# A change to a kernel

A Trainium2 kernel in raw Bass. Each change is traced through the code before it is run; then its result is given, and at the end why.

## The inputs

From the reference program:

~~~python
D_MODEL = 1024
BATCH = 1
SEQ = 1024
DEPTH = 2
DEC_BATCH = 8
DEC_SEQ = 1
PAST_LEN = 2048
PAGE_SIZE = 128
N_MIXERS = 2
HEAD_DIM = 64
RWKV_HEADS = D_MODEL // HEAD_DIM
DECAY_LORA = 64
AAA_LORA = 64
GATE_LORA = 128
N_MIX_VEC = 6
ATT_HEADS = D_MODEL // HEAD_DIM
KV_HEADS = 4
GROUP = ATT_HEADS // KV_HEADS
WINDOW = 128
ATT_BLOCK = 128
ROPE_DIM = HEAD_DIM // 4
ROPE_THETA = 500000.0
D_FF = 4 * D_MODEL
N_RWKV = (DEPTH + N_MIXERS - 1) // N_MIXERS
N_ATTN = DEPTH // N_MIXERS
NORM_EPS = 1e-6
LNX_EPS = 64e-5
N_ADA = 6
kernel_name = 'rwkv7_swa_sink_hybrid_decode_step'
~~~

The reference program's inputs, by name, type and shape:

~~~text
x_prompt: float32 [1, 1024, 1024]
x_sample: float32 [8, 1, 1024]
c_prompt: float32 [1, 1024]
c_sample: float32 [8, 1024]
state_wkv: float32 [1, 8, 16, 64, 64]
state_shift: float32 [1, 8, 1024]
cache_k: float32 [1, 8, 128, 4, 64]
cache_v: float32 [1, 8, 128, 4, 64]
norm1_g: float32 [2, 1024]
norm2_g: float32 [2, 1024]
ada_w: float32 [2, 1024, 6144]
ada_b: float32 [2, 6144]
mlp_up: float32 [2, 1024, 4096]
mlp_down: float32 [2, 4096, 1024]
final_g: float32 [1024]
rw_mix: float32 [1, 6, 1024]
rw_wr: float32 [1, 1024, 1024]
rw_wk: float32 [1, 1024, 1024]
rw_wv: float32 [1, 1024, 1024]
rw_wo: float32 [1, 1024, 1024]
rw_w0: float32 [1, 1024]
rw_w1: float32 [1, 1024, 64]
rw_w2: float32 [1, 64, 1024]
rw_a0: float32 [1, 1024]
rw_a1: float32 [1, 1024, 64]
rw_a2: float32 [1, 64, 1024]
rw_g1: float32 [1, 1024, 128]
rw_g2: float32 [1, 128, 1024]
rw_kk: float32 [1, 1024]
rw_ka: float32 [1, 1024]
rw_rk: float32 [1, 16, 64]
rw_lnx_g: float32 [1, 1024]
rw_lnx_b: float32 [1, 1024]
at_wqkv: float32 [1, 1024, 1536]
at_bqkv: float32 [1, 1536]
at_wo: float32 [1, 1024, 1024]
at_sink: float32 [1, 16]
~~~

## The kernel

This version passes the check below. Parts that the changes do not touch are left out, as marked.

~~~python
from contextlib import ExitStack, contextmanager
import numpy as np
import concourse.bass as bass
from concourse import mybir
F32 = mybir.dt.float32
F32R = mybir.dt.float32r
ALU = mybir.AluOpType
ACT = mybir.ActivationFunctionType
AX = mybir.AxisListType.X
D = 1024
DB = D // 128
SEQ = 1024
DEC = 8
NV = 1 + DEC
TOK = SEQ + DEC
NT = 3
TT = TOK // NT
HD = 64
HEADS = D // HD
C = 64
# ... lines 21 to 78 left out
    def __init__(self, eng, sem, per=0, i=0, base=0):
        self.eng, self.sem, self.n = eng, sem, 0
# ... lines 81 to 92 left out
    net.sems = []
# ... lines 94 to 98 left out
def build(nc, io):
    with ExitStack() as root:
        net = Net()
        net.nc, net.io = nc, io
        def sb(name, shape, dt=F32):
            return root.enter_context(nc.sbuf_tensor(name, shape, dt))
        net.const = sb("const", [128, CONST_N])
        net.param = sb("param", [128, 3 * 128])
        net.mod = sb("mod", [128, 2 * N_ADA * DB, NV])
        net.csil = sb("c_silu", [128, DB, 32])
        net.gain = sb("gain", [128, 4, DB, NV])
        net.ysmp = net.gain[:, 0, :, 0:DEC]
        def scratch(name, shape):
            return nc.dram_tensor(name, shape, F32).ap()
        net.scratch = scratch
        net.x_saved = scratch("x_saved", [128, DB, TOK])
        net.hx_saved = scratch("hx_saved", [128, DB, 1 + TOK])
        net.sL, net.sA, net.sG, net.sRt, net.sAt, net.sBt, net.sKt, net.sVc, net.sBV = (
            scratch("scr_" + n, [DB, 128, TOK]) for n in ("L", "A", "G", "Rt", "At", "Bt", "Kt", "Vc", "BV"))
        net.sM = scratch("scr_M", [NCH, DB, 128, C])
        net.sT = scratch("scr_T", [NCH, DB, 128, C])
        net.sV = scratch("scr_V", [TOK, D])
# ... lines 121 to 130 stand in the diff
                return rwkv.enter_context(nc.sbuf_tensor(name, shape, dt))
            net.sprev, net.pend, net.Ps = keep("sprev", [128, DB, DEC]), keep("pend", [128, DB, NCH]), keep("Ps", [128, DB, DEC])
            with ExitStack() as mixed:
                net.omix = mixed.enter_context(nc.sbuf_tensor("omix", [128, 48], F32))
                net.sprevH, net.sprevL = (mixed.enter_context(nc.sbuf_tensor(f"sprev{n}", [128, DB, DEC], F32R)) for n in "HL")
                with ExitStack() as under:
                    net.xrow = under.enter_context(nc.sbuf_tensor("x_rows", [128, DB, D], F32))
                    net.first_ring = under.enter_context(nc.sbuf_tensor("ada0_ring", [128, 4, Ada.GROUP], F32))
                net.XH, net.XL = (mixed.enter_context(nc.sbuf_tensor(f"hx{n}", [128, DB, 1 + TOK], F32R)) for n in "HL")
                net.HH, net.HL = net.XH[:, :, 1:1 + TOK], net.XL[:, :, 1:1 + TOK]
                with ExitStack() as lora:
                    net.lwH, net.lwL = (lora.enter_context(nc.sbuf_tensor(f"lora_w{n}", [128, 2, DB, LORA], F32R)) for n in "HL")
                    with ExitStack() as first:
                        net.X = first.enter_context(nc.sbuf_tensor("X0", [128, DB, TOK], F32))
                        net.hx = first.enter_context(nc.sbuf_tensor("hx", [128, DB, 1 + TOK], F32))
# ... lines 146 to 150 left out
                    stage_kvr(net)
            with stage(net):
# ... lines 153 to 159 stand in the diff
                with stage(net):
                    stage_attention(net)
            with ExitStack() as pair:
                two = [pair.enter_context(nc.sbuf_tensor(f"two{n}{layer}", [128, DB, TOK], F32R)) for n in "HL"]
                (net.HH, net.HL), (net.GH, net.GL) = (one, two) if layer else (two, one)
# ... lines 165 to 169 left out
class Ada:
    GROUP = 2048
    def __init__(self, net, ctx, tag, slots=4, strips=1, strip=None, ring=None, acc=None, accT=None):
        nc = net.nc
        self.net, self.slots = net, slots
        sem = lambda name: net.semaphore(f"{tag}_{name}")
# ... lines 176 to 203 left out
    def strips_out(self, act, g):
        act.wait_ge(self.s_acc, g + 1)
        act.activation(self.strips[g % len(self.strips)], self.acc[:], ACT.Copy).then_inc(self.s_strip, 1)
# ... lines 207 to 216 left out
    layer = slot // 2
# ... lines 218 to 224 left out
def panel_of(w, m):
    return w[:, bass.ds(m, 128)].rearrange("(k p) m -> p k m", p=128)
def unit_order(layer):
    order = [("o", m, t) for t in range(NT) for m in range(DB)]
    for g in range(FF_GROUPS):
        first = [(0, 0), (0, 1), (1, 0), (1, 1), (0, 2), (1, 2)] if g == 0 else [(j, t) for j in range(2) for t in range(NT)]
# ... lines 231 to 238 left out
def stage_tail(net, layer):
    nc, io = net.nc, net.io
# ... lines 241 to 243 left out
    X, HH, HL, GH, GL, raw, wH, wL = net.X, net.HH, net.HL, net.GH, net.GL, net.raw, net.wH, net.wL
# ... lines 245 to 249 left out
    panels = [("o", m) for m in range(DB)]
    for g in range(FF_GROUPS):
        panels += [("u", g * DB + j) for j in range(DB)] + [("d", g * DB + m) for m in range(DB)]
    if layer == 0:
        panels += [("kv", p) for p in range(4)] + [("q", p) for p in range(2)]
    number = {what: w for w, what in enumerate(panels)}
    ring = [what for what in panels if what[0] != "o" and not (what[0] == "d" and what[1] >= LAST + 2) and what not in (("kv", 0), ("kv", 1))]
    ring_of = {what: r for r, what in enumerate(ring)}
    last_unit, added = {}, []
    for u, (kind, p, _) in enumerate(order):
        last_unit[kind, p] = u
        added.append((added[-1] if added else 0) + (kind in "od"))
    SPREAD = {1: (0,), 2: (1, 2), 3: (3,), 4: (4,), 5: (5,), 6: (6,), 7: (7,)}
# ... lines 263 to 269 stand in the diff
    row_after = {2 + 18 * (i // DB) + 2 * (i % DB): i for i in range(ROWS)}
    strip_after, turn_after, turned_after, bias_after = ({at + 18 * g: g for g in range(ROWS // DB)} for at in (16, 17, 18, 19))
    with ExitStack() as ctx:
        def sb(name, shape, dt=F32):
            return ctx.enter_context(nc.sbuf_tensor(f"t{layer}_{name}", shape, dt))
        def sem(name):
            return net.semaphore(f"t{layer}_{name}")
        def bank(name):
            return ctx.enter_context(nc.psum_tensor(f"t{layer}_{name}", [128, 512], F32))
        gsq = sb("g", [128, 3, TT])
        shared = net.shared
        smp = sb("smp", [128, DEC])
        sq, rs = shared[:, 0:TT], shared[:, TT:2 * TT]
        sums = [shared[:, (2 + i) * TT:(3 + i) * TT] for i in range(2)]
# ... lines 284 to 291 stand in the diff
        s_sq, s_first, s_sum, s_one, s_mean, s_root, s_rs = sem("sq"), sem("first"), sem("sum"), sem("one"), sem("mean"), sem("root"), sem("rs")
        s_xn, s_xs, s_xs2, s_aff, s_nh, s_nl = sem("xn"), sem("xs"), sem("xs2"), sem("aff"), sem("nh"), sem("nl")
        s_x, s_ph, s_pl = [sem(f"x{t}") for t in range(NT)], sem("ph"), sem("pl")
# ... lines 295 to 298 left out
        else:
            fg, fsq = shared[:, 0:D], shared[:, D:D + 512]
# ... lines 301 to 303 left out
            TILES = [(i * 128, 128) for i in range(SEQ // 128)] + [(SEQ, DEC)]
        ident, ones = c_(net, "ident"), c_(net, "ones")
# ... lines 306 to 311 stand in the diff
                return panel_of(wo, p * 128)
            if kind == "u":
                return panel_of(up, p * 128)
            if kind in ("kv", "q"):
                return panel_of(io["at_wqkv"][0], HEADS * HD + (p + 2) % 4 * 128 if kind == "kv" else p * 128)
            g, m = p // DB, p % DB
            return panel_of(down[g * 1024:(g + 1) * 1024, :], m * 128)
        def place(kind, p):
            flat = lambda x: x[:].rearrange("p b t -> p (b t)")
            if kind == "o" and p < HERE:
                return [x[:, p] for x in (wH, wL)]
            if kind == "o":
                return [flat(x)[:, p * 1024:(p + 1) * 1024].rearrange("p (k m) -> p k m", k=DB) for x in (GH, GL)]
            if (kind, p) in ring_of:
                return [x[:, ring_of[kind, p] % 2] for x in (wH, wL)]
            i = p - LAST - 2 if kind == "d" else DB - 2 + p
            return [flat(x)[:, i * 1024:(i + 1) * 1024].rearrange("p (k m) -> p k m", k=DB) for x in (HH, HL)]
# ... lines 329 to 335 left out
        def norm_to(i):
            return (HH, HL) if i == 0 else (GH, GL)
        def prep(q):
            if layer == 1:
                return [X[:, q % DB, third[q // DB]]]
            return PLACES[slot_of[q]]
        @block.sync
# ... lines 343 to 349 stand in the diff
                n = TT if t < NT - 1 else PROMPT
                y, bv, g = prep(q)
                s_to = s_in[slot_of[q]]
                if turn_of[q]:
                    sp.wait_ge(s_pl, last_in[q] + 1)
# ... lines 355 to 363 left out
            if layer == 0:
                for q in range(2, 3 * DB):
                    load_piece(q)
# ... lines 367 to 373 stand in the diff
            w = EARLY + 2 * HERE
            row = 0
            while w < len(panels):
                weights(w)
                if layer == 1 and w in (5, 8, 9):
                    t = (5, 8, 9).index(w)
                    sp.wait_ge(s_pl, (t + 1) * DB)
                    load_x(t)
                if panels[w] in (("kv", 1), ("kv", 3)):
                    save(panels[w][1] // 2)
# ... lines 384 to 396 left out
            else:
                sp.wait_ge(s_nl, 3 * DB)
                sp.dma_start(fg, io["final_g"].rearrange("(a d) -> a d", a=1).to_broadcast([128, D])).then_inc(s_fg, 16)
                for i, (at, n) in enumerate(TILES):
                    sp.wait_ge(s_fy, 2 * i + 2)
                    to = io["out_y_prompt"][0, at:at + n] if n == 128 else io["out_y_sample"].rearrange("b o d -> (b o) d")
                    sp.dma_start(to, raw[0:n, i % 2].rearrange("p k m -> p (k m)")).then_inc(s_fout[i % 2], 16)
                for s in range(2):
                    sp.wait_ge(s_fout[s], 16 * ((len(TILES) + 1 - s) // 2))
# ... lines 406 to 419 stand in the diff
                if kind == "o":
                    pe.wait_ge(s_pl, t * DB + k + 1)
# ... lines 422 to 427 left out
            def inner(kind, p, t, k, out):
                high, low = place(kind, p)
                h, l = (GH, GL) if kind in ("d", "kv") else (HH, HL)
                pe.matmul(out, high[:, k, :], h[:, k, third[t]], start=(k == 0), stop=False)
                pe.matmul(out, high[:, k, :], l[:, k, third[t]], start=False, stop=False)
                return pe.matmul(out, low[:, k, :], h[:, k, third[t]], start=False, stop=(k == DB - 1))
            def freed(u):
# ... lines 435 to 438 left out
                else:
# ... lines 440 to 447 stand in the diff
                    ready(kind, p, t, k)
# ... lines 449 to 465 left out
                    ins.then_inc(s_ft, 1)
# ... lines 467 to 480 stand in the diff
                if kind == "o" and p == 0 and t:
# ... lines 482 to 509 left out
        def _(act):
# ... lines 511 to 518 stand in the diff
                    r = ring_of[kind, p]
                    if r >= 2:
                        act.wait_ge(s_done, last_unit[ring[r - 2]] + 1)
                    elif layer == 1:
# ... lines 523 to 529 stand in the diff
                if m == 0:
                    if n >= 2:
# ... lines 532 to 543 left out
            def squared_high(i):
                _, p, t = ups[i]
                act.wait_ge(s_g, i + 1)
                act.activation(GH[:, p % DB, third[t]], gsq[:, i % 3, :], ACT.Copy).then_inc(s_gh, 1)
# ... lines 548 to 550 left out
            def normed(i, t, b):
# ... lines 552 to 558 left out
                act.activation(norm_to(i)[0][:, b, third[t]], x, ACT.Copy).then_inc(s_nh, 1)
            def affine(q):
# ... lines 561 to 564 left out
                if q >= 2:
                    act.wait_ge(s_in[slot_of[q]], 48 * (turn_of[q] + 1))
# ... lines 567 to 569 left out
            def prepared(q):
# ... lines 571 to 573 left out
                act.activation(HH[:, b, third[t]], prep(q)[0], ACT.Copy).then_inc(s_ph, 1)
            def prepare(t, b):
                q = t * DB + b
                if layer == 0 and q + 1 < 3 * DB:
                    affine(q + 1)
                prepared(q)
# ... lines 580 to 591 left out
            def key_or_value(u):
                _, p, t = order[u]
                at = PARAM_AT["at_bqkv"] + DB + (p + 2) % 4
                act.wait_ge(s_done, u + 1)
                act.wait_ge(s_saved[t], 16)
# ... lines 597 to 610 stand in the diff
                        prepare(t + 1, p)
                    if t == 0 and layer == 0 and p in (0, 2):
                        high(6 + p // 2)
                    if t == 0 and layer == 1 and p < 4:
                        high(4 + p)
# ... lines 616 to 621 left out
                    if t == 1 + layer and p in (3, 5):
                        high(DB + p // 2 - 1)
# ... lines 624 to 672 left out
        def _(dve):
            def add_gated_third(u):
                kind, p, t = order[u]
                m, gate = p % DB, gates[kind]
                dve.wait_ge(s_done, u + 1)
                if kind == "o" and m == 0:
                    dve.wait_ge(s_x[t], 16)
                a, z = t * TT, min((t + 1) * TT, SEQ)
                x = X[:, m, a:z]
                ins = dve.scalar_tensor_tensor(out=x, in0=acc[u % 4][:, 0:z - a], scalar=gate[:, m, 0:1], in1=x, op0=ALU.mult, op1=ALU.add)
                if t < NT - 1:
                    ins.then_inc(s_add, 1)
                    return
                dve.wait_ge(s_add, added[u] - 1)
                dve.tensor_tensor(smp[:], acc[u % 4][:, PROMPT:TT], gate[:, m, 1:NV], ALU.mult).then_inc(s_smp, 1)
                dve.wait_ge(s_smp, p + 1 if kind == "o" else DB + p + 1)
                dve.tensor_tensor(X[:, m, SEQ:TOK], X[:, m, SEQ:TOK], smp[:], ALU.add).then_inc(s_add, 1)
            def add_square(i, t, m):
                n = i * NT + t
                dve.wait_ge(s_sq, n * (DB - 1) + m)
                if m == 1:
                    dve.wait_ge(s_first, n + 1)
                else:
                    dve.wait_ge(s_sum, n * (DB - 1) + m - 1)
                dve.tensor_tensor(sums[n % 2], sums[n % 2], sq, ALU.add).then_inc(s_sum, 1)
            def mean(i, t):
# ... lines 699 to 702 left out
                dve.tensor_scalar(rs, spare[0][:, 0:TT], 1.0 / D, EPS, ALU.mult, ALU.add).then_inc(s_mean, 1)
# ... lines 704 to 722 left out
            def norm_low(i, t, b):
                q = (i * NT + t) * DB + b
                high, low = norm_to(i)
                dve.wait_ge(s_nh, q + 1)
                dve.tensor_tensor(low[:, b, third[t]], xn[q % 2], high[:, b, third[t]].bitcast(F32), ALU.subtract).then_inc(s_nl, 1)
            def prepare(q):
                if layer == 1:
                    prep_low(q)
                    return
                y, bv, g = prep(q)
                t = q // DB
                dve.wait_ge(s_paff, q + 1 if t < NT - 1 else 2 * DB + 2 * (q - 2 * DB) + 2)
# ... lines 735 to 742 stand in the diff
                dve.tensor_tensor(HL[:, b, third[t]], prep(q)[0], HH[:, b, third[t]].bitcast(F32), ALU.subtract).then_inc(s_pl, 1)
            def squared(i):
# ... lines 745 to 747 left out
            def low(i):
                _, p, t = ups[i]
                dve.wait_ge(s_gh, i + 1)
                dve.tensor_tensor(GL[:, p % DB, third[t]], gsq[:, i % 3, :], GH[:, p % DB, third[t]].bitcast(F32), ALU.subtract).then_inc(s_gl, 1)
            def tile_mean(i):
# ... lines 753 to 755 left out
                dve.tensor_scalar(m, ss[0:n, s, 0:1], 1.0 / D, EPS, ALU.mult, ALU.add).then_inc(s_fm, 1)
                dve.wait_ge(s_fm, 2 * i + 1)
                dve.scalar_tensor_tensor(out=m, in0=ss[0:n, s, 1:2], scalar=1.0 / D, in1=m, op0=ALU.mult, op1=ALU.add).then_inc(s_fm, 1)
            def tile_out(i):
                s, n = i % 2, TILES[i][1]
# ... lines 761 to 767 stand in the diff
                if i >= 2:
                    dve.wait_ge(s_fout[s], 16 * (i // 2))
                rows = raw[0:n, s].rearrange("p k m -> p (k m)")
                for h in range(2):
                    c = slice(512 * h, 512 * h + 512)
                    dve.scalar_tensor_tensor(out=rows[:, c], in0=spare[2 * s + h][0:n], scalar=m, in1=fg[0:n, c], op0=ALU.mult, op1=ALU.mult).then_inc(s_fy, 1)
            if layer == 0:
# ... lines 775 to 790 stand in the diff
                        mean(0, t - 1)
                    if t and p == 1:
# ... lines 793 to 796 left out
                if kind == "u":
                    if (p, t) == (0, 0):
                        add_square(0, NT - 1, DB - 1)
                    i = piece_of[kind, p, t]
                    squared(i)
                    if i % (DB * NT):
                        low(i - 1)
# ... lines 804 to 858 left out
        self.eng, self.sem, self.n = eng, sem, 0
# ... lines 860 to 865 left out
LORA = 256
LORA_AT = {"w": (0, 64, 1), "a": (64, 64, 4), "g": (128, 128, 5)}
def stage_front(net):
    nc, io = net.nc, net.io
    X, hx = net.X, net.hx
    with ExitStack() as ctx:
        def sb(name, shape, dt=F32):
            return ctx.enter_context(nc.sbuf_tensor(f"f_{name}", shape, dt))
        def sem(name):
            return net.semaphore(f"f_{name}")
        param_rows, junk = sb("param_rows", [128, 3, 128]), sb("junk", [128, D])
        cur, prev, rows = sb("cur", [128, DB, LORA]), sb("prev", [128, DB, LORA]), sb("shift_rows", [NV, D])
# ... lines 878 to 889 left out
        s_xn, s_pad0, s_gain, s_smp, s_hA, s_hD, s_hi, s_lo, s_pad = sem("xn"), sem("pad0"), sem("gain"), sem("smp"), sem("hA"), sem("hD"), sem("hi"), sem("lo"), sem("pad")
# ... lines 891 to 906 left out
        def _(sp):
# ... lines 908 to 930 left out
            sp.dma_start(io["out_shift_prompt"].rearrange("a b d -> (a b) d"), rows[0:1, :]).then_inc(s_out, 16)
            sp.dma_start(io["out_shift_sample"].rearrange("a b d -> (a b) d"), rows[1:NV, :]).then_inc(s_out, 16)
# ... lines 933 to 935 left out
        def _(pool):
            for i, x in enumerate((prev, cur)):
# ... lines 938 to 940 left out
                pool.tensor_tensor(net.lwL[:, 1 - i], x[:], net.lwH[:, 1 - i].bitcast(F32), ALU.subtract).then_inc(s_wl, 1)
# ... lines 942 to 1008 left out
        def _(act):
# ... lines 1010 to 1015 left out
            def high(b):
                made(act, b)
                act.activation(net.HH[:, b, :], hx[:, b, 1:1 + TOK], ACT.Copy).then_inc(s_hi, 1)
            act.dma_start(xsrow, io["x_sample"].rearrange("b o d -> (b o) d")).then_inc(s_xs, 16)
            act.dma_start(rows[0:DEC], io["state_shift"][0]).then_inc(s_shift, 16)
# ... lines 1021 to 1027 left out
            for t in range(DB):
# ... lines 1029 to 1031 left out
                if t == 0:
                    act.wait_ge(s_free, SHIFT + 1)
                    act.activation(net.sprevH[:], net.sprev[:], ACT.Copy).then_inc(s_sph, 1)
                act.wait_ge(s_tp, turn_of[t] + 1)
                act.activation(X[:, 4:8, t * 128:(t + 1) * 128], tp[turn_of[t] % 2][:, 4:8, :], ACT.Copy).then_inc(s_freeA, 1)
# ... lines 1037 to 1040 left out
            act.activation(net.lwH[:, 1], prev[:], ACT.Copy).then_inc(s_wh, 1)
            act.wait_ge(s_wc, 1)
            act.activation(net.lwH[:, 0], cur[:], ACT.Copy).then_inc(s_wh, 1)
# ... lines 1044 to 1047 left out
            for b in range(0, DB, 2):
                affine(b)
                if b == 0:
                    act.wait_ge(s_pad0, 1)
                    for x in (net.XH, net.XL):
                        act.activation(x[:, :, 0:1], hx[:, :, 0:1], ACT.Copy).then_inc(s_pad, 1)
# ... lines 1054 to 1057 left out
        def _(dve):
# ... lines 1059 to 1074 left out
            def mean(h):
                dve.wait_ge(s_ss, 5 + 4 * h)
                c = slice(4 * h, 4 + 5 * h)
                dve.tensor_scalar(rs[:, c], ss[:, c], 1.0 / D, EPS, ALU.mult, ALU.add).then_inc(s_ms, 1)
# ... lines 1079 to 1093 left out
            def low(b):
                dve.wait_ge(s_hi, b + 1)
                dve.tensor_tensor(net.HL[:, b, :], hx[:, b, 1:1 + TOK], net.HH[:, b, :].bitcast(F32), ALU.subtract).then_inc(s_lo, 1)
# ... lines 1097 to 1107 left out
            dve.tensor_tensor(net.sprevL[:], net.sprev[:], net.sprevH[:].bitcast(F32), ALU.subtract).then_inc(s_spl, 1)
# ... lines 1109 to 1127 left out
            dve.tensor_tensor(cur[:], cur[:], prev[:], ALU.subtract).then_inc(s_wc, 1)
# ... lines 1129 to 1140 left out
            smp = hx[:, :, 1 + SEQ:1 + TOK]
            dve.tensor_tensor(smp, smp, gain[:, :, 1:NV], ALU.mult).then_inc(s_smp, 1)
            dve.wait_ge(s_smp, 1)
            dve.tensor_tensor(smp, smp, shift[:, :, 1:NV], ALU.add).then_inc(s_smp, 1)
# ... lines 1145 to 1152 left out
            for n in range(2):
                dve.wait_ge(s_last, n + 1)
                dve.tensor_copy(rows[:, n * 512:(n + 1) * 512].rearrange("v (q c) -> v q c", q=4), tp[1][0:NV, 4 * n:4 * n + 4, :]).then_inc(s_lastc, 1)
# ... lines 1156 to 1158 left out
class Blend:
    def __init__(self, net, ctx, tag, which, places):
        nc = net.nc
        self.net, self.which, self.places = net, which, places
        sem = lambda name: net.semaphore(f"{tag}_{name}")
        self.hx = ctx.enter_context(nc.sbuf_tensor(f"{tag}_hx", [128, 2, 1 + TOK], F32))
# ... lines 1165 to 1183 left out
    def high(self, act, q):
        act.wait_ge(self.s_xm, 2 * q + 2)
        act.activation(self.net.HH[:, q % DB, :], self.places[q], ACT.Copy).then_inc(self.s_hi, 1)
    def low(self, dve, q):
        dve.wait_ge(self.s_hi, q + 1)
        dve.tensor_tensor(self.net.HL[:, q % DB, :], self.places[q], self.net.HH[:, q % DB, :].bitcast(F32), ALU.subtract).then_inc(self.s_lo, 1)
def stage_loras(net):
    nc, io = net.nc, net.io
    with ExitStack() as ctx:
        def sb(name, shape, dt=F32):
            return ctx.enter_context(nc.sbuf_tensor(f"lora_{name}", shape, dt))
        def sem(name):
            return net.semaphore(f"lora_{name}")
# ... lines 1197 to 1244 left out
        def _(pe):
            def first(out, cols, k):
# ... lines 1247 to 1312 left out
        def _(act):
# ... lines 1314 to 1328 left out
            for n in range(NT):
                act.wait_ge(s_acc, n + 1)
                act.activation(inner[64:128, n * TT:(n + 1) * TT], ps[64:128, n, 0:TT], ACT.Copy).then_inc(s_in, 1)
# ... lines 1332 to 1391 left out
def stage_kvr(net):
    nc, io = net.nc, net.io
    NP = 3 * DB
    V0, R0 = DB, 2 * DB
    with ExitStack() as ctx:
        def sb(name, shape, dt=F32):
            return ctx.enter_context(nc.sbuf_tensor(f"kvr_{name}", shape, dt))
        def sem(name):
            return net.semaphore(f"kvr_{name}")
        xm = sb("xm", [128, 3, TOK])
        raw = sb("wraw", [128, 2, DB, 128])
        wH, wL = sb("wH", [128, 2, DB, 128], F32R), sb("wL", [128, 2, DB, 128], F32R)
# ... lines 1404 to 1422 left out
        s_raw = [sem("raw0"), sem("raw1")]
        s_high, s_low, s_done, s_free, s_freeR, s_used = sem("high"), sem("low"), sem("done"), sem("free"), sem("freeR"), sem("used")
# ... lines 1425 to 1447 left out
        def _(sp):
            def weights(p):
                if p >= 2:
                    sp.wait_ge(s_low, p - 1)
                sp.dma_start(raw[:, p % 2], panel(p)).then_inc(s_raw[p % 2], 16)
# ... lines 1453 to 1577 left out
        def _(pool):
            for p in range(NP):
                pool.wait_ge(s_high, p + 1)
                pool.tensor_tensor(wL[:, p % 2], raw[:, p % 2], wH[:, p % 2].bitcast(F32), ALU.subtract).then_inc(s_low, 1)
        @block.tensor
        def _(pe):
# ... lines 1584 to 1707 left out
            for p in range(NP):
                pe.wait_ge(s_low, p + 1)
# ... lines 1710 to 1715 left out
        def _(act):
            def high(p):
                act.wait_ge(s_raw[p % 2], 16 * (p // 2 + 1))
                if p >= 2:
                    act.wait_ge(s_done, (p - 1) * NT)
                act.activation(wH[:, p % 2], raw[:, p % 2], ACT.Copy).then_inc(s_high, 1)
            def copies(p):
                for n in range(NT):
                    t = slice(n * TT, (n + 1) * TT)
                    act.wait_ge(s_done, p * NT + n + 1)
                    if p < V0:
                        if p >= 2 and n == 0:
                            act.wait_ge(s_at, p - 1)
                        act.activation(k[:, p % 2, t], acc[:, n, 0:TT], ACT.Copy).then_inc(s_free, 1)
                    else:
# ... lines 1731 to 1734 left out
                        act.activation(v[:, q % 2, t], acc[:, n, 0:TT], ACT.Copy).then_inc(s_free, 1)
# ... lines 1736 to 1762 left out
            def turned(q):
# ... lines 1764 to 1766 left out
                for h in range(2):
                    act.wait_ge(s_t, 3 * q + h + 1)
                    act.activation(tok[:, 4 * h:4 * h + 4, :], tb[h], ACT.Copy).then_inc(s_tev, 1)
                act.wait_ge(s_t, 3 * q + 3)
                act.activation(stok, ps[0:DEC, 2, 0:128], ACT.Copy).then_inc(s_tev, 1)
            def left_out(j):
                act.wait_ge(s_Q, j + 1)
                for h in range(2):
                    r = slice(64 * h + 32, 64 * h + 64)
                    x = ZX[r, j // 4, 0:C * C].rearrange("p (c t) -> p c t", t=C)[:, 16 * (j % 4):16 * (j % 4) + 16, 0:32]
                    act.activation(x, pX[j % 2][r], ACT.Copy).then_inc(s_Qev, 1)
            def right_out(j):
                act.wait_ge(s_X, j + 1)
                for h in range(2):
                    r = slice(64 * h, 64 * h + 32)
                    x = ZX[r, j // 4, 0:C * C].rearrange("p (c t) -> p c t", t=C)[:, 16 * (j % 4):16 * (j % 4) + 16, 32:64]
                    act.activation(x, pX[j % 2][r], ACT.Copy).then_inc(s_Xev, 1)
# ... lines 1784 to 1847 left out
        def _(dve):
# ... lines 1849 to 1951 left out
            for b in range(DB):
                blend.low(dve, DB + b)
# ... lines 1954 to 1958 left out
class Samples:
    ROWS = HD // NCH
    LINKS = 9
    def __init__(self, net, ctx):
        nc = net.nc
        self.net = net
        def sb(name, shape):
# ... lines 1966 to 1972 stand in the diff
        self.sa, self.y = sb("sa", [128, self.ROWS]), sb("y", [128, HD])
        self.s_in, self.s_S, self.s_t, self.s_tev = sem("in"), sem("S"), sem("t"), sem("tev")
        self.s_rows, self.s_vec, self.s_dv, self.s_out = sem("rows"), sem("vec"), sem("dv"), sem("out")
        self.s_var, self.s_root, self.s_inv, self.s_n, self.s_yT, self.s_kept = sem("var"), sem("root"), sem("inv"), sem("n"), sem("yT"), sem("kept")
    def load(self, act, which):
        net = self.net
# ... lines 1979 to 1994 left out
    def spread(self, act, banks):
        for n in range(10):
            act.wait_ge(self.s_t, n + 1)
            act.activation(self.rows[:, n // 2, (n % 2) * 512:(n % 2) * 512 + 512].rearrange("s (q c) -> s q c", q=4), banks[n % 5][0:DEC], ACT.Copy).then_inc(self.s_tev, 1)
        act.wait_ge(self.s_tev, 10)
        act.dma_start(self.net.sSmp.rearrange("i s c -> s i c"), self.rows[:]).then_inc(self.s_rows, 16)
        act.wait_ge(self.s_rows, 16)
# ... lines 2002 to 2004 left out
    def step(self, dve, c, part):
# ... lines 2006 to 2009 left out
        rows = bass.ds(c * self.ROWS, self.ROWS)
# ... lines 2011 to 2053 left out
    def kept(self, act, bank):
        act.wait_ge(self.s_yT, 1)
        for a in range(2):
            src = bank[0:HD, :].rearrange("p (s b a) -> p a b s", b=DB, a=2)[:, a]
            act.activation(self.net.ysmp[64 * a:64 * a + 64], src, ACT.Copy).then_inc(self.s_kept, 1)
        act.wait_ge(self.s_kept, 2)
def stage_scan(net):
    nc, io = net.nc, net.io
    Q = DB // 2
    BODY = 4
    with ExitStack() as ctx:
        def sb(name, shape, dt=F32):
            return ctx.enter_context(nc.sbuf_tensor(f"c_{name}", shape, dt))
        def sem(name):
            return net.semaphore(f"c_{name}")
# ... lines 2069 to 2083 left out
        smp = Samples(net, ctx)
        s_zero, s_zeroB, s_zeroP, s_zeroV, s_ld = sem("zero"), sem("zeroB"), sem("zeroP"), sem("zeroV"), [sem("ld0"), sem("ld1")]
        s_next = sem("next")
        s_U, s_SA, s_D, s_Y, s_G, s_Gev = sem("U"), sem("SA"), sem("D"), sem("Y"), sem("G"), sem("Gev")
# ... lines 2088 to 2106 left out
        def values(eng, two, s):
            for c in range(2):
                rows = net.sV[bass.ds(two * 2 * C + c * C, C)].rearrange("t (b h d) -> h t b d", h=2, d=HD)
                for h in range(2):
                    r = slice(64 * h, 64 * h + 64)
                    eng.dma_start(V[r, s, c, :, r], rows[h]).then_inc(s_ld[s], 16)
# ... lines 2113 to 2115 left out
        def _(sp):
            def load(i, s, first):
# ... lines 2118 to 2123 left out
                if first:
# ... lines 2125 to 2131 left out
                if not first:
                    values(sp, two, s)
            for s in range(2):
                load(0, s, True)
# ... lines 2136 to 2143 stand in the diff
                y, bv, g = net.early(q)
# ... lines 2145 to 2151 stand in the diff
            pool.memset(BK[:, 0, 0], 0.0).then_inc(s_zeroP, 1)
            pool.memset(BK[:, 1], 0.0).then_inc(s_zeroP, 1)
# ... lines 2154 to 2163 left out
            def normalise(c, k, full=True):
# ... lines 2165 to 2171 left out
                pool.tensor_tensor(y, y, each(ym[:]), ALU.subtract).then_inc(s_yc, 1)
# ... lines 2173 to 2260 left out
        def _(act):
# ... lines 2262 to 2266 left out
            def work(c, k, i, last):
# ... lines 2268 to 2277 left out
                act.activation(Y[:, k], pY[:], ACT.Copy).then_inc(s_Yev, 1)
                turned(c, k, i)
            def turned(c, k, i):
                e = (k - Y_LAG) % BODY
                slot, place = e // 2, e % 2
# ... lines 2283 to 2287 left out
                act.activation(Yt[:, slot, :, place, :].rearrange("p (q h) t -> p q h t", h=2), pT[:].rearrange("p q (h t) -> p q h t", h=2), ACT.Copy).then_inc(s_yTe, 1)
# ... lines 2289 to 2296 left out
            for n, bank in enumerate((pSA, pD)):
                act.wait_ge(s_T, n + 1)
                act.activation(St[:, 4 * n:4 * n + 4, :], bank[:], ACT.Copy).then_inc(s_Tev, 1)
# ... lines 2300 to 2315 left out
        def _(dve):
# ... lines 2317 to 2341 left out
            def work(c, k, i, last):
# ... lines 2343 to 2348 left out
                dve.wait_ge(smp.s_S, 16)
                dve.wait_ge(smp.s_vec, 96)
# ... lines 2351 to 2398 left out
def stage_attention(net):
    nc, io = net.nc, net.io
# ... lines 2401 to 2404 left out
    with ExitStack() as ctx:
        def sb(name, shape, dt=F32):
            return ctx.enter_context(nc.sbuf_tensor(f"a_{name}", shape, dt))
        def sem(name):
            return net.semaphore(f"a_{name}")
        X, HH, HL, raw, wH, wL = net.X, net.HH, net.HL, net.raw, net.wH, net.wL
# ... lines 2411 to 2423 left out
        pS = [ctx.enter_context(nc.psum_tensor(f"a_pS{i}", [128, 4, 256], F32)) for i in range(2)]
# ... lines 2425 to 2430 left out
        rows = flat(pS[1])
        s_raw, s_high, s_low, s_done, s_q = [sem("raw0"), sem("raw1")], sem("high"), sem("low"), sem("done"), sem("q")
# ... lines 2433 to 2455 left out
        def _(sp):
# ... lines 2457 to 2466 left out
            def weights(p):
                if p >= 4:
                    sp.wait_ge(s_low, p - 3)
                w = panel_of(io["at_wqkv"][0], p * 128) if p < DB else panel_of(io["at_wo"][0], (p - DB) * 128)
                sp.dma_start(raw[:, p % 2], w).then_inc(s_raw[p % 2], 16)
# ... lines 2472 to 2507 left out
            for s in range(2):
                sp.wait_ge(s_raw[s], 16 * (DB // 2 + 1))
        @block.gpsimd
        def _(pool):
# ... lines 2512 to 2521 left out
            def low(p):
                pool.wait_ge(s_high, p - 1)
                pool.tensor_tensor(wL[:, p % 2], raw[:, p % 2], wH[:, p % 2].bitcast(F32), ALU.subtract).then_inc(s_low, 1)
# ... lines 2525 to 2539 left out
            pool.wait_ge(s_low, DB)
# ... lines 2541 to 2547 left out
        def _(pe):
# ... lines 2549 to 2566 left out
            def unit(u):
                p, t = u // NT, u % NT
                if p >= 2:
                    pe.wait_ge(s_low, p - 1)
# ... lines 2571 to 2582 left out
            def scores(n):
                k, t = group(n)
                first, lo = max(t - 1, 0) * 128, low_key(t)
# ... lines 2586 to 2683 left out
        def _(act):
            def high(p):
                act.wait_ge(s_raw[p % 2], 16 * (p // 2))
                act.wait_ge(s_done, NT * (p - 1))
                act.activation(wH[:, p % 2], raw[:, p % 2], ACT.Copy).then_inc(s_high, 1)
# ... lines 2689 to 2704 left out
            def turned(n):
# ... lines 2706 to 2709 left out
                act.activation(PT[:, :, 0:blocks, :], pT[:, :, 0:blocks, :], ACT.Copy).then_inc(s_pt, 1)
# ... lines 2711 to 2841 left out
    arrays, io = {}, {}
# ... lines 2843 to 2845 left out
        io[name] = nc.dram_tensor(f"in_{name}", a.shape, F32, kind="ExternalInput").ap()
# ... lines 2847 to 2853 left out
    arrays, io = layout(nc, inputs)
# ... lines 2855 to 2857 left out
~~~

## The check

Each version is built for the chip and then run in the instruction-level simulator with its race detector on. The run must end, and the outputs must be finite and agree with the reference within bounds. A version can fail by a data race, a semaphore race, a deadlock, NaN or inf, wrong values, a read of memory that it has not written, or a refusal by the build. The simulator fills memory that was never written with NaN and refuses most reads of bytes that still belong to an earlier tile. The race detector takes semaphore waits and drains, with what follows from them, as order. Queue order serves between TensorE's matmuls and transposes, except in the row-tile case below; on another engine it does not order a compute instruction's write after an earlier compute instruction's read, whatever the distance. It also counts as data races, when nothing orders them, two engines on one PSUM bank and 32-partition quadrant, reads included; two matmuls from different row tiles of one tiling mode into one bank and quadrant; and two Pool instructions in which different Q7 cores both read or both write the same 16 partitions, the cores being counted from each operand's start partition. A wait on an engine's compute instruction covers its earlier compute instructions. Most reads of SBUF or PSUM bytes last written under another tensor's name are refused, padding included.

## Change 1, to the kernel above

~~~diff
--- before.py
+++ after.py
@@ -121,10 +121,15 @@
         net.sYc = scratch("scr_Yc", [DB, 128, Y_PAD * C + SEQ])
         net.sSmp = scratch("scr_Smp", [5, DEC, D])
         with ExitStack() as high:
-            kept = 2 * DB * 128 + 6 * TT
-            high.enter_context(nc.sbuf_tensor("below", [128, nc.sbuf_bytes_remaining // 4 - kept], F32))
+            panels = 2 * DB * 128
+            high.enter_context(nc.sbuf_tensor("below", [128, nc.sbuf_bytes_remaining // 4 - 2 * panels - 6 * TT], F32))
+            with ExitStack() as first:
+                net.step_rows = first.enter_context(nc.sbuf_tensor("step_rows", [DEC, 5, D], F32))
             net.shared = high.enter_context(nc.sbuf_tensor("shared", [128, 6 * TT], F32))
             net.raw = high.enter_context(nc.sbuf_tensor("raw", [128, 2, DB, 128], F32))
+            with ExitStack() as first:
+                net.raw2 = first.enter_context(nc.sbuf_tensor("raw2", [128, 2, DB, 128], F32))
+            net.wL = high.enter_context(nc.sbuf_tensor("wL", [128, 2, DB, 128], F32R))
         net.early = lambda q: [net.shared[:, (3 * q + i) * TT:(3 * q + i + 1) * TT] for i in range(3)]
         with ExitStack() as rwkv:
             def keep(name, shape, dt=F32):
@@ -153,7 +158,7 @@
                 stage_scan(net)
         net.X = sb("X", [128, DB, TOK])
         one = [sb(f"one{n}", [128, DB, TOK], F32R) for n in "HL"]
-        net.wH, net.wL = (sb(f"w{n}", [128, 2, DB, 128], F32R) for n in "HL")
+        net.wH = sb("wH", [128, 2, DB, 128], F32R)
         for layer in range(2):
             if layer == 1:
                 net.HH, net.HL = one
@@ -263,7 +268,7 @@
     SQUEEZE = {(0, 1): (0, 1), (1, 0): (2, 3, 4, 5), (1, 1): (6, 7)}
     third = [slice(t * TT, (t + 1) * TT) for t in range(NT)]
     PROMPT = TT - DEC
-    slot_of = [5, 6] + [(2 + i) % 5 for i in range(10)] + [i % 3 for i in range(12)]
+    slot_of = [5, 6] + [(2 + i) % 5 for i in range(10)] + [(2 + i) % 3 for i in range(12)]
     turn_of = [slot_of[:q].count(slot_of[q]) for q in range(3 * DB)]
     last_in = [max((p for p in range(q) if slot_of[p] == slot_of[q]), default=None) for q in range(3 * DB)]
     ROWS = 3 * DB if layer == 0 else 0
@@ -284,8 +289,9 @@
         xn = [shared[:, (4 + i) * TT:(5 + i) * TT] for i in range(2)]
         acc = [bank(f"acc{i}") for i in range(4)]
         spare = [bank(f"spare{i}") for i in range(4)]
-        s_raw, s_early = [sem("raw0"), sem("raw1")], [sem("early0"), sem("early1")]
-        EARLY, HERE = (DB + 2, 0) if layer == 0 else (0, 2)
+        s_raw, s_early = [sem("raw0"), sem("raw1")], [sem(f"early{i}") for i in range(4)]
+        EARLY, HERE, OWN = (DB + 2, 0, 2) if layer == 0 else (0, 2, 2)
+        s_lowD = sem("lowD")
         s_high, s_low, s_done, s_add, s_smp = sem("high"), sem("low"), sem("done"), sem("add"), sem("smp")
         s_g, s_gh, s_gl = sem("g"), sem("gh"), sem("gl")
         s_relu = sem("relu")
@@ -306,6 +312,8 @@
         PLACES = [[X[:, 3 * s + i, third[t]] for i in range(3)] for t, s in ((2, 0), (2, 1))] + [[gsq[:, i, :] for i in range(3)]]
         PLACES += [[X[:, 3 * s + i, third[1]] for i in range(3)] for s in range(2)] + [net.early(q) for q in range(2)]
         block = ctx.enter_context(nc.Block())
+        def raw_of(w):
+            return (net.raw2 if layer == 0 and w in (2, 3, 6, 7) else raw)[:, w % 2]
         def source(w):
             kind, p = panels[w]
             if kind == "o":
@@ -343,7 +351,7 @@
         def _(sp):
             def weights(w):
                 if w >= HERE + 2:
-                    sp.wait_ge(s_low, w - 1 - HERE)
+                    sp.wait_ge(s_low, w - 1 - OWN)
                 sp.dma_start(raw[:, w % 2], source(w)).then_inc(s_raw[w % 2], 16)
             def load_piece(q):
                 t, b = q // DB, q % DB
@@ -367,7 +375,7 @@
                     if q == 6:
                         load_x(0)
                     if q == 13:
-                        sp.wait_ge(s_pl, 12)
+                        sp.wait_ge(s_pl, 10)
                         load_x(1)
                 sp.wait_ge(s_pl, 3 * DB)
                 load_x(2)
@@ -406,14 +414,19 @@
         @block.gpsimd
         def _(pool):
             for w, (kind, p) in enumerate(panels):
-                if w < HERE:
+                if w < OWN:
+                    if layer == 0:
+                        pool.wait_ge(s_lowD, w + 1)
+                        pool.dma_start(raw_of(w), source(w + 4)).then_inc(s_early[w], 16)
                     continue
                 pool.wait_ge(s_high, w + 1 - HERE)
+                if w == DB and layer == 0:
+                    pool.wait_ge(s_low, DB - OWN)
                 high, low = place(kind, p)
-                pool.tensor_tensor(low, raw[:, w % 2], high.bitcast(F32), ALU.subtract).then_inc(s_low, 1)
-                if w + 2 < EARLY:
-                    pool.wait_ge(s_low, w + 1)
-                    pool.dma_start(raw[:, w % 2], source(w + 2)).then_inc(s_early[w % 2], 16)
+                pool.tensor_tensor(low, raw_of(w), high.bitcast(F32), ALU.subtract).then_inc(s_low, 1)
+                if w + 4 < EARLY:
+                    pool.wait_ge(s_low, w + 1 - OWN)
+                    pool.dma_start(raw_of(w), source(w + 4)).then_inc(s_early[w % 4], 16)
         @block.tensor
         def _(pe):
             def ready(kind, p, t, k):
@@ -440,8 +453,8 @@
                     pe.wait_ge(s_add, added[u])
             def unit(u):
                 kind, p, t = order[u]
-                if number[kind, p] >= HERE:
-                    pe.wait_ge(s_low, number[kind, p] + 1 - HERE)
+                if number[kind, p] >= OWN:
+                    pe.wait_ge(s_low, number[kind, p] + 1 - OWN)
                 if u >= 4:
                     freed(u - 4)
                 for k in range(DB):
@@ -467,14 +480,15 @@
             u = 0
             if layer == 0:
                 pe.sem_inc(ada.s_used, ada.slots)
-                pe.wait_ge(s_low, 2)
                 for k in range(DB):
                     ready("o", 0, 0, k)
-                    for m in range(2):
+                    for m in range(4):
+                        if k == 0:
+                            pe.wait_ge(*((s_lowD, m + 1) if m < OWN else (s_low, m + 1 - OWN)))
                         ins = inner("o", m, 0, k, acc[m][:, 0:TT])
                         if k == DB - 1:
                             ins.then_inc(s_done, 1)
-                u = 2
+                u = 4
             while u < len(order):
                 kind, p, t = order[u]
                 unit(u)
@@ -511,8 +525,8 @@
             def high(w):
                 kind, p = panels[w]
                 if w < EARLY:
-                    if w >= 2:
-                        act.wait_ge(s_early[w % 2], 16 * (w // 2))
+                    if w >= 4:
+                        act.wait_ge(s_early[w % 4], 16 * (w // 4))
                 elif w >= 2 * HERE:
                     act.wait_ge(s_raw[w % 2], 16 * ((w - EARLY - 2 * HERE) // 2 + 1))
                 if (kind, p) in ring_of:
@@ -523,7 +537,7 @@
                         act.wait_ge(s_done, last_unit["o", r] + 1)
                 elif kind in ("d", "kv"):
                     act.wait_ge(s_done, at_unit["u", LAST + DB - 1, NT - 1] + 1)
-                act.activation(place(kind, p)[0], raw[:, w % 2], ACT.Copy).then_inc(s_high, 1)
+                act.activation(place(kind, p)[0], raw_of(w), ACT.Copy).then_inc(s_high, 1)
             def square(i, u, m, t):
                 n = i * NT + t
                 act.wait_ge(s_add, added[u])
@@ -597,14 +611,13 @@
                 act.wait_ge(s_xn, (NT + t + 1) * DB)
                 act.activation(X[:, p, third[t]], acc[u % 4][:, 0:TT], ACT.Identity, bias=net.param[:, at:at + 1]).then_inc(s_kv, 1)
             if layer == 0:
+                high(0)
                 affine(0)
-            if layer == 0:
-                high(0)
                 high(1)
             for b in range(DB):
                 prepare(0, b)
-                if b in ((1, 3, 5, 7) if layer == 0 else (3, 7)):
-                    high(2 + b // (2 + 2 * layer))
+                if b in ((0, 1, 5, 7) if layer == 0 else (3, 7)):
+                    high(2 + ((0, 1, 5, 7) if layer == 0 else (3, 7)).index(b))
             for u, (kind, p, t) in enumerate(order):
                 if kind == "o":
                     if t < NT - 1:
@@ -735,8 +748,14 @@
                 dve.tensor_tensor(y, y, bv, ALU.add).then_inc(s_padd, 1)
                 dve.wait_ge(s_padd, 2 * q + 1)
                 dve.tensor_tensor(y, y, g, ALU.mult).then_inc(s_padd, 1)
-                if q:
+                if q % DB:
                     prep_low(q - 1)
+                if q % DB == DB - 1:
+                    prep_low(q)
+            def own_low(w):
+                high, low = place("o", w)
+                dve.wait_ge(s_high, w + 1)
+                dve.tensor_tensor(low, raw_of(w), high.bitcast(F32), ALU.subtract).then_inc(s_lowD, 1)
             def prep_low(q):
                 t, b = q // DB, q % DB
                 dve.wait_ge(s_ph, q + 1)
@@ -761,7 +780,7 @@
                 m = root[0:n, s:s + 1]
                 if i == 0:
                     dve.wait_ge(s_fg, 16)
-                    dve.wait_ge(s_low, len(panels) - HERE)
+                    dve.wait_ge(s_low, len(panels) - OWN)
                 dve.wait_ge(s_froot, i + 1)
                 dve.reciprocal(m, m).then_inc(s_finv, 1)
                 dve.wait_ge(s_finv, i + 1)
@@ -775,16 +794,16 @@
                 dve.sem_inc(ada.s_strip, 1)
                 dve.sem_inc(ada.s_mod, 1)
             for b in range(DB):
+                if layer == 0 and b < OWN:
+                    own_low(b)
                 prepare(b)
             for u, (kind, p, t) in enumerate(order):
                 if kind == "o":
-                    if t < NT - 1:
-                        prepare((t + 1) * DB + p)
-                        if layer == 0 and (t, p) == (NT - 2, DB - 1):
-                            prep_low(3 * DB - 1)
                     if t and p == 0:
                         add_square(0, t - 1, DB - 1)
                     add_gated_third(u)
+                    if t < NT - 1:
+                        prepare((t + 1) * DB + p)
                     if p >= 2:
                         add_square(0, t, p - 1)
                     if t and p == 0:
@@ -1966,7 +1985,7 @@
             return ctx.enter_context(nc.sbuf_tensor(f"step_{name}", shape, F32))
         sem = lambda name: net.semaphore(f"step_{name}")
         self.cols = sb("cols", [128, 4, DB, DEC])
-        self.rows = sb("rows", [DEC, 5, D])
+        self.rows = net.step_rows
         self.vec = sb("vec", [128, 6, HD])
         self.S = sb("S", [128, HD, HD])
         self.t1, self.t2, self.t3 = (sb(n, [128, self.ROWS, HD]) for n in ("t1", "t2", "t3"))
@@ -2136,8 +2155,9 @@
             with sp.Fori(1, NCH // BODY) as i:
                 for s in range(2):
                     load(i, s, False)
-            for w in range(2):
-                sp.dma_start(net.raw[:, w], panel_of(io["rw_wo"][0], w * 128)).then_inc(s_next, 16)
+            sp.wait_ge(smp.s_rows, 16)
+            for w in range(4):
+                sp.dma_start((net.raw, net.raw2)[w // 2][:, w % 2], panel_of(io["rw_wo"][0], w * 128)).then_inc(s_next, 16)
             for s in range(2):
                 sp.wait_ge(s_yst[s], 48)
             for q in range(2):
@@ -2145,7 +2165,7 @@
                 sp.dma_start(y, net.sYc[q][:, Y_PAD * C:Y_PAD * C + TT]).then_inc(s_next, 16)
                 sp.dma_start(bv, net.sBV[q][:, 0:TT]).then_inc(s_next, 16)
                 sp.dma_start(g, net.sG[q][:, 0:TT]).then_inc(s_next, 16)
-            sp.wait_ge(s_next, 128)
+            sp.wait_ge(s_next, 160)
             smp.store(sp)
         @block.gpsimd
         def _(pool):
~~~

### Trace

Step 1. Hunks in order.
- Allocation: `below` shrinks by one panel pair. `step_rows` takes the address of `shared`/`raw` and beyond. `raw2` takes the address of `wL`, which moves to the top.
- `net.wH` alone stays low.
- `slot_of` for q 12..23 becomes `(2 + i) % 3`.
- `s_early` grows to four, `OWN` = 2, and `s_lowD` is new.
- `raw_of(w)` is new.
- SP: the `s_low` wait uses OWN, and `load_x(1)` waits for 10.
- Pool: own panels are skipped, refills run four ahead, and there is a guard at w == DB.
- PE: `unit` thresholds change; the opening covers four units and ends with `u = 4`.
- ACT: `high` changes its waits, source and order.
- DVE: `own_low` is new, `prep_low` timing changes, and `add_gated_third` precedes `prepare`.
- Samples use `net.step_rows`. Scan's SP waits on `s_rows`, loads four panels, and its total becomes 160.

Step 2. Space. `shared` is 6*344*4 = 8256 bytes; `raw` and `wL` are 8192 each, 24640 together. `step_rows` is 5*1024*4 = 20480, so it covers `shared`, `raw` and 4032 bytes of the `raw2` region. `below` loses 8192, but the scan gives up 20480 of rows, and the tail moves an 8192-byte `wL` upward. Nothing grows against its limit.

Step 3. Could the panel loads overwrite `step_rows` while it is still being read? `spread` writes all ten pieces, waits `s_tev` 10, and its DMA to `sSmp` adds 16 to `s_rows`. SP issues `sp.wait_ge(smp.s_rows, 16)` before the first panel load, and the `early` loads follow on SP. The Trainium skill says a full DMA increment means the data has landed. Ten DMAs give 160, matching the new total. Uses of `rows` in the omitted lines of `Samples` cannot be checked.

Step 4. `raw2` against `wL`. Layer 0 panels 0..7 go to GH/GL, so `wL` is first written by panel 8. Pool there waits `s_low` >= DB - OWN = 6, which is panels 2..7. Each of those subtractions followed the ACT read through `s_high`. Every `raw2` reader is ordered before the `wL` write.

Step 5. Refills. w=0: Pool waits `s_lowD` 1, then loads panel 4 into raw[0]. w=2: after `s_low` 1, panel 6 goes into raw2[0], which is `raw_of(6)`. w=4: after `s_low` 3, panel 8 goes into raw[0] and `s_early[0]` reaches 32; `high(8)` waits 16*(8//4) = 32. The second increment is issued only after panel 4 was consumed, so the two do not mix. SP's weights(10) waits `s_low` 7, which is panel 8. Layer 1 has HERE = OWN = 2, so its numbers are unchanged.

Step 6. DVE/ACT/PE start. ACT runs high(0), affine(0), high(1), then prepare(0,0) and high(2), prepare(0,1) and high(3). DVE runs own_low(0) at `s_high` 1, prepare(0), own_low(1) at 2, prepare(1). affine(1) precedes prepared(0), so prepare(1) is fed. At q=7 both prep_low(6) and prep_low(7) run, so `s_pl` reaches 8 before add_gated_third(0) waits on `s_done` 1. No cycle appears.

Step 7. Slots: q=2..11 use 2,3,4,0,1,2,3,4,0,1; q=12.. use 2,0,1. load_piece(13) uses slot 0, last q=10, so it waits `s_pl` 11. Slots 3 and 4 are last used by q=8 and 9, so load_x(1) is safe at 10. q=16 uses slot 0 after q=13 and waits 14; prep_low(13) runs in prepare(14), before ACT reaches affine(16). That holds.

Step 8. Layer 1 order. add_gated_third now runs before prep_low of the next third. Panel 7 is loaded before load_x(1), whose `s_pl` 16 wait then follows add_gated_third(7). Thirds are disjoint, so no cycle or overwrite is seen.

Step 9. PE opening. The four accumulations use acc[0..3], four separate banks, so one start flag does not clear another. At k = 0 the waits are s_lowD 1, 2 and s_low 1, 2. `s_done` rises in order, and unit(4) frees unit 0.

Step 10. What ran between units in the old opening's shadow? The printed line is `row_after = {2 + 18 * (i // DB) + 2 * (i % DB): i for i in range(ROWS)}`. For layer 0 ROWS is 24, and the keys are 2,4,6,...,16, then 20,...,34, then 38,...,52. Row 0 sits at u = 2. PE owns row consumption: `pe.sem_inc(ada.s_used, ada.slots)` frees the ring on that engine. Before, the opening ended with `u = 2`, so the first loop trip was unit(2) and key 2 was met. Now `u = 4`, so the first trip is unit(4) with row 1. The opening is printed whole and issues no row; `row_after` is unchanged, and no hunk adds row 0.

Step 11. Consequence. The lines that look the dictionary up (482 to 509) are left out, so their form is not certain. Keyed by u, as the name and the old first trip at 2 suggest, row 0 is never multiplied. Rows 1..7 of group 0 would then accumulate without row 0's contribution, and without an opening start flag if row 0 carries it. The Trainium skill states that a group whose first matmul lacks the clearing flag adds to what PSUM holds where the bit is set, with no error. The ring would run with one free count fewer: 23 consumed for 24 loads. If it did not hang, the strip at u = 16 would be copied, and layer 1's modulation would be wrong.

Step 12. Weighing. The new aliases, refills and thresholds close: `s_rows`, `s_low` 6 and `s_early` order them. What stays open is the skipped key u = 2. The forecast is finite wrong values through layer 1's modulation, with doubt because the lookup is unprinted. If the lookup tolerates the skip, the version should pass; its riskiest access is then the panel load over `step_rows`, closed by `sp.wait_ge(smp.s_rows, 16)`.

Verdict before the run: it gives wrong values (chance of passing: 45 in 100).

### Result

The version passed the check. It also gave the right result on a Trainium2 chip.

## Why change 1 passed

A near version deadlocked:

~~~text
DeadlockException: Deadlock detected!
simulate(): machine quiescent with 40 timeline(s) still parked — deadlock:
  core 0 I-16099: parked on SemWait { wait: SyncWait { sync_type: semaphore, id: 143, ant_name: Some("t0_padd"), wait_mode: sem_ge_imm, wait_value: Some(18), wait_reg: None }, receive_overhead_ns: 8 }
  core 0 I-17340: parked on SemWait { wait: SyncWait { sync_type: semaphore, id: 109, ant_name: Some("t0_done"), wait_mode: sem_ge_imm, wait_value: Some(1), wait_reg: None }, receive_overhead_ns: 11 }
[cut]
~~~

From that version to this one:

~~~diff
--- before.py
+++ after.py
@@ -749,6 +749,8 @@
                 dve.wait_ge(s_padd, 2 * q + 1)
                 dve.tensor_tensor(y, y, g, ALU.mult).then_inc(s_padd, 1)
-                if q:
+                if q % DB:
                     prep_low(q - 1)
+                if q % DB == DB - 1:
+                    prep_low(q)
             def own_low(w):
                 high, low = place("o", w)
@@ -803,6 +805,4 @@
                     if t < NT - 1:
                         prepare((t + 1) * DB + p)
-                        if layer == 0 and (t, p) == (NT - 2, DB - 1):
-                            prep_low(3 * DB - 1)
                     if p >= 2:
                         add_square(0, t, p - 1)
~~~

The place most easily broken is the hand-over from the first third to the first output unit. DVE now runs `add_gated_third(u)` before `prepare((t + 1) * DB + p)`. Its first wait is `dve.wait_ge(s_done, u + 1)`, so 1. The opening's matmuls wait `pe.wait_ge(s_pl, t * DB + k + 1)`, which is 8 at k = 7, before the instruction that carries `s_done`.

Two lines supply the eighth increment: `if q % DB == DB - 1:` and `prep_low(q)`. At q = 7 they follow `prep_low(6)`, so `s_pl` is 8 before DVE blocks. At q = 8 `if q % DB:` skips the repeat; at q = 15 and q = 23 the third is finished in the same way, so the separate `prep_low(3 * DB - 1)` could go.

The near version had `if q:` with `prep_low(q - 1)`. Then `prep_low(7)` lies in `prepare(8)`, behind the `s_done` wait, and `s_pl` stays at 7. Its message fits: I-17340 waits for `t0_done` 1, and I-16099 waits for `t0_padd` 18, the count after both increments of q = 8, which `prepare(8)` never gave.

The rule comes from the code: an engine blocked on a wait cannot issue the later increment on which that wait depends. The near version was not run on a chip.

The trace in hindsight. Steps 10 and 11 went wrong. They took the key 2 of `row_after = {2 + 18 * (i // DB) + 2 * (i % DB): i for i in range(ROWS)}` as one PE loop index which `u = 4` skips, and assumed that row 0 would be lost. No printed line ties the key to that index in that way. Step 11 owned that, yet step 12 still made it the forecast. The run refutes the loss, since the outputs were right; how the row is issued is not shown. The count in step 11 of 23 rows consumed fell with the assumption.

Step 6 had reached the real risk and closed it with the right numbers: `prep_low(7)` at q = 7, `s_pl` 8, then the wait for `s_done` 1. Step 12 should have ranked this hand-over as the riskiest place, in place of the load over `step_rows`. The printed guard `if q % DB == DB - 1:` and the moved `prepare` showed it before the run.

To carry over. When a blocking consumer is moved ahead of a software-pipelined producer on one engine, count whether the lagging last item of each group is issued before the wait that depends on it. A suspicion whose lookup is not printed should not outweigh a closed count.
